# A change to a kernel

A Trainium2 kernel in raw Bass. Each change is traced through the code before it is run; then its result is given, and at the end why.

## The inputs

From the reference program:

~~~python
D_MODEL = 1024
BATCH = 1
SEQ = 256
DEPTH = 2
DEC_BATCH = 8
DEC_SEQ = 4
PAST_LEN = 2048
PAGE_SIZE = 128
HEAD_DIM = 64
MIX_WIDTH = D_MODEL
A_GROUPS = ((128, 1), (512, 4), (2048, 16))
A_HEADS_PER_GROUP = 2
A_HEADS = A_HEADS_PER_GROUP * len(A_GROUPS)
A_WIDTH = A_HEADS * HEAD_DIM
B_WIDTH = (MIX_WIDTH - A_WIDTH) // 2
C_WIDTH = MIX_WIDTH - A_WIDTH - B_WIDTH
C_HEADS = C_WIDTH // HEAD_DIM
CONV_WIDTH = 3
CHUNK = 128
BAND_BLOCK = 128
N_BUCKETS = 32
REL_MAX_DIST = 2048
PEER_HEADS = 8
N_KEYS = 128
N_EXPERTS = N_KEYS * N_KEYS
D_KEY = 256
TOPK_HALF = 16
TOPK = 16
PEER_BLOCK = 256
EPS = 1e-6
NEG = -1e30
SCALE = HEAD_DIM ** -0.5
IN_COLS = 3 * A_WIDTH + 3 * B_WIDTH + 2 * C_WIDTH
IN_SPLITS = (A_WIDTH, 2 * A_WIDTH, 3 * A_WIDTH, 3 * A_WIDTH + B_WIDTH, 3 * A_WIDTH + 2 * B_WIDTH,
             3 * A_WIDTH + 3 * B_WIDTH, 3 * A_WIDTH + 3 * B_WIDTH + C_WIDTH)
kernel_name = 'hymba_dilated_conv_gmlp_peer_step'
_drawn_inputs = setup_inputs
def setup_inputs(seed: int = 0) -> dict:
    key = jax.random.key(seed)
    ks = jax.random.split(key, 24)
    f32 = jnp.float32
    def nrm(k, shape, scale):
        return jax.random.normal(k, shape, f32) * scale
    return {
        'x_prompt': nrm(ks[0], (BATCH, SEQ, D_MODEL), 1.0),
        'x_sample': nrm(ks[1], (DEC_BATCH, DEC_SEQ, D_MODEL), 1.0),
        'cache_a_kv_w128': nrm(ks[2], (DEPTH, DEC_BATCH, min(A_GROUPS[0][0], PAST_LEN), 2, A_HEADS_PER_GROUP, HEAD_DIM), 1.0),
        'cache_a_kv_w512': nrm(ks[3], (DEPTH, DEC_BATCH, min(A_GROUPS[1][0], PAST_LEN), 2, A_HEADS_PER_GROUP, HEAD_DIM), 1.0),
        'cache_a_kv_w2048': nrm(ks[4], (DEPTH, DEC_BATCH, min(A_GROUPS[2][0], PAST_LEN), 2, A_HEADS_PER_GROUP, HEAD_DIM), 1.0),
        'state_b_conv': nrm(ks[5], (DEPTH, DEC_BATCH, CONV_WIDTH - 1, B_WIDTH), 1.0),
        'rel_bias': nrm(ks[6], (N_BUCKETS, A_HEADS), 0.5),
        'norm_mix': 1.0 + nrm(ks[7], (DEPTH, D_MODEL), 0.05),
        'w_in': nrm(ks[8], (DEPTH, D_MODEL, IN_COLS), D_MODEL ** -0.5),
        'q_norm': 1.0 + nrm(ks[9], (DEPTH, HEAD_DIM), 0.05),
        'k_norm': 1.0 + nrm(ks[10], (DEPTH, HEAD_DIM), 0.05),
        'conv_w': nrm(ks[11], (DEPTH, CONV_WIDTH, B_WIDTH), CONV_WIDTH ** -0.5),
        'c_v_norm': 1.0 + nrm(ks[12], (DEPTH, C_HEADS, HEAD_DIM), 0.05),
        'c_ws': nrm(ks[13], (DEPTH, C_HEADS, CHUNK, CHUNK), CHUNK ** -0.5),
        'c_bs': 1.0 + nrm(ks[14], (DEPTH, C_HEADS, CHUNK), 0.1),
        'w_out': nrm(ks[15], (DEPTH, MIX_WIDTH, D_MODEL), MIX_WIDTH ** -0.5),
        'norm_ffn': 1.0 + nrm(ks[16], (DEPTH, D_MODEL), 0.05),
        'peer_wq': nrm(ks[17], (DEPTH, D_MODEL, PEER_HEADS * D_KEY), D_MODEL ** -0.5),
        'peer_k1': nrm(ks[18], (DEPTH, N_KEYS, D_KEY // 2), (D_KEY // 2) ** -0.5),
        'peer_k2': nrm(ks[19], (DEPTH, N_KEYS, D_KEY // 2), (D_KEY // 2) ** -0.5),
        'peer_u': nrm(ks[20], (DEPTH, N_EXPERTS, D_MODEL), D_MODEL ** -0.5),
        'peer_v': nrm(ks[21], (DEPTH, N_EXPERTS, D_MODEL), 0.25),
    }
def setup_inputs(seed=0):
    import zlib
    import numpy as np
    out = dict(_drawn_inputs(seed))
    spreads = {}
    factors = {'q_norm': 5.394}
    for name, (base, spread) in spreads.items():
        noise = np.random.default_rng([zlib.crc32(name.encode()), seed]).standard_normal(out[name].shape)
        drawn = base * np.exp(spread * noise) if base else spread * noise
        out[name] = __import__('jax').numpy.asarray(drawn.astype(out[name].dtype))
    for name, factor in factors.items():
        out[name] = (out[name] * factor).astype(out[name].dtype)
    return out
~~~

## The kernel

This version passes the check below. Parts that the changes do not touch are left out, as marked.

~~~python
from contextlib import ExitStack
import numpy as np
import concourse.bass as bass
from concourse import mybir
F32 = mybir.dt.float32
U32 = mybir.dt.uint32
ACT = mybir.ActivationFunctionType
ALU = mybir.AluOpType
AX = mybir.AxisListType
P = 128
D = 1024
DEPTH = 2
SEQ = 256
NB, NT = 8, 4
NS = NB * NT
TOKENS = SEQ + NS
TILES = 3
ROWS = (P, P, NS)
T0 = (0, P, 2 * P)
HD = 64
GROUPS = ((128, 1), (512, 4), (2048, 16))
NG = len(GROUPS)
HEADS = 2 * NG
AW = HEADS * HD
BW = (D - AW) // 2
CW = D - AW - BW
CH = CW // HD
IN_COLS = 3 * AW + 3 * BW + 2 * CW
KCH = D // P
# ... lines 30 to 44 left out
N_BUCKETS = 32
# ... lines 46 to 52 left out
TOP = 16
# ... lines 54 to 70 left out
PITCH = 384
# ... lines 72 to 77 left out
def slot_table():
    slot, before, use, count, last = [], [], [], [0] * SLOTS, [None] * SLOTS
    at = 0
# ... lines 81 to 93 left out
        last[j] = n
# ... lines 95 to 102 left out
def shape_constants():
# ... lines 104 to 134 left out
    ident = np.zeros((P, 2, P), np.float32)
# ... lines 136 to 138 left out
    means = np.zeros((P, 2, P), np.float32)
# ... lines 140 to 142 left out
    sixteen = np.tile(np.arange(TOP, dtype=np.float32), (P, 1))
# ... lines 144 to 147 left out
def trunk(nc, io):
    ctx = ExitStack()
    with ctx:
        def sb(name, shape, dt=F32):
            return ctx.enter_context(nc.sbuf_tensor(name, shape, dt))
        def sem(name):
            return ctx.enter_context(nc.semaphore(name))
# ... lines 155 to 160 left out
        sbias = sb("sbias", [NS, HEADS, P + NS])
        ident2 = sb("ident2", [P, 2, P])
        means = sb("means", [P, 2, P])
        sixteen = sb("sixteen", [P, TOP])
        relb = sb("relb", [N_BUCKETS + 1, HEADS])
        junk = sb("junk", [P, D])
        arena = sb("arena", [P, 16384])
# ... lines 168 to 171 left out
        gains = sb("gains", [P, DEPTH, 2 * KCH + 2])
        gcv = sb("gcv", [P, DEPTH, CW])
        cwt = sb("cwt", [P, DEPTH, 3, 3])
        brow = sb("brow", [CH, DEPTH, P])
        cst = sb("cst", [P, DEPTH, 3, 2 * NB])
        ktt = sb("ktt", [P, DEPTH, 2, NK])
        wmt = sb("wmt", [P, DEPTH, CH, P])
        wss = sb("wss", [NS, DEPTH, CH, NS])
        pick_head = sb("pick_head", [CH, CH, HD])
        rs = sb("rs", [P, TOKENS])
        eps = sb("eps", [P, 1])
        hcv = sb("hcv", [P, TILES, CH])
        crt = sb("crt", [P, 3, 2 + 2 * NB])
        nmax = sb("nmax", [P, HEADS])
        nall = sb("nall", [P, 2])
        dmax = sb("dmax", [P, HEADS])
        esum = sb("esum", [P, HEADS])
        part = sb("part", [P, HEADS])
        total = sb("total", [P, 2])
        share = sb("share", [P, HEADS])
# ... lines 192 to 213 left out
        ring = [arena[:, 2 * D * j:2 * D * (j + 1)] for j in range(8)]
        ring += [flat_yt[:, 0:2 * D], flat_w[:, 0:2 * D], flat_w[:, 2 * D:4 * D], flat_qf[:, 0:2 * D], flat_qf[:, 2 * D:4 * D]]
        at = 0
        def take(n):
            nonlocal at
            at += n
            return arena[:, at - n:at]
        raw = take(6 * TOKENS).rearrange("p (j n) -> p j n", j=6)
        sqb = take(6 * TOKENS).rearrange("p (j n) -> p j n", j=6)
        tok = take(TILES * TOK).rearrange("p (i n) -> p i n", i=TILES)
        qt = take(NG * TOKENS).rearrange("p (g n) -> p g n", g=NG)
        kt = take(NG * TOKENS).rearrange("p (g n) -> p g n", g=NG)
        lgp = take(2 * HEADS * 2 * P).rearrange("p (a h n) -> p a h n", a=2, h=HEADS)
        lgs = take(HEADS * (P + NS)).rearrange("p (h n) -> p h n", h=HEADS)
        zt = take(3 * (SEQ + 2)).rearrange("p (c n) -> p c n", c=3)
# ... lines 229 to 241 stand in the diff
        kq = cand[:, 0:NT * AW].rearrange("p (t n) -> p t n", t=NT)
        qbs = [scores[:, 0:NT * AW].rearrange("p (t n) -> p t n", t=NT), flat_xn[:, 0:NT * AW].rearrange("p (t n) -> p t n", t=NT)]
        pt1 = flat_xn[:, NT * AW:NT * AW + 12 * P].rearrange("p (s n) -> p s n", s=12)
# ... lines 245 to 251 stand in the diff
        cother = flat_qf[0:NS, 3400:3400 + P + NS]
        relw = cand[0:N_BUCKETS + 1, 0:HEADS * P].rearrange("p (h n) -> p h n", h=HEADS)
        relt = cand[0:N_BUCKETS + 1, 1024:1024 + HEADS * P].rearrange("p (h n) -> p h n", h=HEADS)
        bank = [ctx.enter_context(nc.psum_tensor(f"bank{i}", [P, 512], F32)) for i in range(8)]
        lg_ps = {1: (((0, 2), bank[4][:, 0:512]), ((1, 3), bank[5][:, 0:512]), ((4,), bank[6][:, 0:256]), ((5,), bank[7][:, 0:256])),
                 0: (((0, 2, 4), bank[3][:, 0:384]), ((1, 3, 5), bank[4][:, 0:384]))}
        new_ps = [bank[b][0:NS, 0:NG * NS].rearrange("p (h n) -> p h n", h=NG) for b in (7, 3)]
        old_ps = [bank[b][0:NS, 0:3 * P].rearrange("p (h n) -> p h n", h=3) for b in (7, 3)]
        prob_banks = {1: (bank[5], bank[6], bank[7]), 0: (bank[3], bank[4])}
        ya_bank = {1: bank[6], 0: bank[5]}
        pts_ps = bank[6][:, 0:HEADS * NS].rearrange("p (h n) -> p h n", h=HEADS)
        pte_ps = bank[6][:, 256:256 + HEADS * NS].rearrange("p (h n) -> p h n", h=HEADS)
# ... lines 264 to 273 stand in the diff
        w_loaded = [sem("w_loaded0"), sem("w_loaded1")]
        sq_done, ms_ps, root_done, xt_done = sem("sq_done"), sem("ms_ps"), sem("root_done"), sem("xt_done")
        x_done, xs_ps, xs_done = sem("x_done"), sem("xs_ps"), sem("xs_done")
        in_ps, took_a, took_d = sem("in_ps"), sem("took_a"), sem("took_d")
        cv_sq, cv_mean, cv_root, vc_done = sem("cv_sq"), sem("cv_mean"), sem("cv_root"), sem("vc_done")
        qms_ps, qk_root, qk_done = sem("qms_ps"), sem("qk_root"), sem("qk_done")
        row_ps, row_copied, q_written = sem("row_ps"), sem("row_copied"), sem("q_written")
        k_in, v_in, q_in = [sem(f"k_in{j}") for j in range(4)], [sem(f"v_in{j}") for j in range(NB)], [sem(f"q_in{j}") for j in range(2)]
        kq_done, kq_summed, new_read = sem("kq_done"), sem("kq_summed"), sem("new_read")
        logit_ps, max_done, exp_done, prob_done = sem("logit_ps"), sem("max_done"), sem("exp_done"), sem("prob_done")
        probt_ps, probt_done, ya_ps, ya_done = sem("probt_ps"), sem("probt_done"), sem("ya_ps"), sem("ya_done")
        pnew_ps, pnew_done, pv_done, yas_done, yb_done = sem("pnew_ps"), sem("pnew_done"), sem("pv_done"), sem("yas_done"), sem("yb_done")
        rows_out, shift_out, y_out, conv_kept = sem("rows_out"), sem("shift_out"), sem("y_out"), sem("conv_kept")
        h_ps, h_done, hsq_done, hms_ps, hroot_done, ht_done = (
            sem("h_ps"), sem("h_done"), sem("hsq_done"), sem("hms_ps"), sem("hroot_done"), sem("ht_done"))
        xn_ps, xn_done = sem("xn_ps"), sem("xn_done")
        qf_ps, qf_done = sem("qf_ps"), sem("qf_done")
        wq_loaded = [sem(f"wq_loaded{c}") for c in range(2, N_Q)]
        score_ps, score_done, pick_done, gexp_done, idx_done, gate_done = (
            sem("score_ps"), sem("score_done"), sem("pick_done"), sem("gexp_done"), sem("idx_done"), sem("gate_done"))
        row_in = [sem(f"row_in{j}") for j in range(SLOTS)]
        dot_done, diag_done, v_used = sem("dot_done"), sem("diag_done"), sem("v_used")
        N_ROWS = 2 + NG * NT + 2 + 1
        ident = ident2[:, 0, :]
# ... lines 298 to 304 left out
        def ms_bank(i):
            return bank[(2, 0, 7)[i]]
        def wq_home(chunk):
            return ring[chunk] if chunk < N_Q - 1 else flat_xn[:, D:3 * D]
        def out_bank(name):
            return bank[OUTS.index(name) % 3]
        def by_act(l, name):
            return len(BY_ACT) * l + BY_ACT.index(name) + 1
        def by_dve(l, name):
            return len(BY_DVE) * l + BY_DVE.index(name) + 1
# ... lines 315 to 330 stand in the diff
                    if which in ("A", "B"):
                        dst, src = wring[:, c % 2, 0:KCH * TOK_W], io["w_tok"][l, 0 if which == "A" else 1]
                    else:
                        dst, src = wring[:, c % 2, 0:KCH * PAIR], io["w_col"][l, which]
                elif c < N_IN + N_OUT:
# ... lines 336 to 338 left out
                sp.dma_start(dst, src).then_inc(w_loaded[c % 2], 16)
            def load_q(l, chunk):
                sp.dma_start(wq_home(chunk), io["peer_wq"][l, chunk]).then_inc(wq_loaded[chunk - 2], 16)
            load_w(0, 0)
            load_w(0, 1)
            for l in range(DEPTH):
                sp.dma_start(gcv[:, l, :], io["c_v_norm"].rearrange("l h d -> l (h d)")[l].partition_broadcast(P)).then_inc(small_loaded, 16)
                sp.dma_start(brow[:, l, :], io["c_bs"][l]).then_inc(small_loaded, 16)
                sp.dma_start(cwt[:, l, 0:2, :], io["conv_cols"][l, 0:2 * P].rearrange("(c p) j -> p c j", p=P)).then_inc(small_loaded, 16)
                sp.dma_start(cwt[0:64, l, 2, :], io["conv_cols"][l, 2 * P:BW]).then_inc(small_loaded, 16)
                sp.dma_start(cst[:, l, 0:2, :], io["state_cols"][l, 0:2 * P].rearrange("(c p) j -> p c j", p=P)).then_inc(small_loaded, 16)
                sp.dma_start(cst[0:64, l, 2, :], io["state_cols"][l, 2 * P:BW]).then_inc(small_loaded, 16)
                sp.dma_start(ktt[:, l, :, :], io["key_cols"][l]).then_inc(small_loaded, 16)
            for l in range(DEPTH):
                if l:
                    sp.wait_ge(v_used, COLS * (l - 1) + LAST_WRING + 1)
                    load_w(l, 0)
                    load_w(l, 1)
                for c in range(2, N_IN + 2):
                    sp.wait_ge(in_ps, len(OUTS) * l + IN_DONE[c - 2])
                    load_w(l, c)
                for c in range(N_IN + 2, N_W):
                    sp.wait_ge(h_ps, 8 * l + 2 * (c - 2 - N_IN + 1))
                    load_w(l, c)
                    if c == N_IN + 2:
                        sp.wait_ge(rows_out, 16 * N_ROWS * (l + 1))
# ... lines 365 to 367 left out
            for i in range(TILES):
                sp.wait_ge(x_done, 3 * (DEPTH - 1) + i + 1)
                if i < 2:
                    sp.dma_start(io["y_prompt"][0, i * P:(i + 1) * P], xn[:, i, :]).then_inc(y_out, 16)
                else:
                    sp.dma_start(io["y_sample"].rearrange("b t d -> (b t) d"), xn[0:NS, 2, :]).then_inc(y_out, 16)
            sp.wait_ge(y_out, 48)
            sp.wait_ge(shift_out, 16 * 3 * NB * DEPTH)
# ... lines 376 to 390 stand in the diff
            def load_k(l, b):
                pool.dma_start(kc[:, b % 4], io["cache_rows"][l, b, 0]).then_inc(k_in[b % 4], 16)
            def load_v(l, b):
                pool.dma_start(vc[b], io["cache_rows"][l, b, 1]).then_inc(v_in[b], 16)
            def load_q(b):
                pool.dma_start(qbs[b % 2], qrows.rearrange("(b t) n -> b t n", t=NT)[b].partition_broadcast(P)).then_inc(q_in[b % 2], 16)
            for l in range(0, DEPTH):
                if l:
                    pool.wait_ge(v_used, COLS * l)
                else:
                    pool.wait_ge(bias_sample, 1)
                for b in range(4):
                    load_k(l, b)
                if l == 0:
                    pool.wait_ge(mask_loaded, 16 * DEPTH * (1 + NB))
                    pool.affine_select(out=wmt[:, :, :, :].rearrange("p l h n -> p (l h) n"), in_=wmt[:, :, :, :].rearrange("p l h n -> p (l h) n"),
                                       pattern=[[0, DEPTH * CH], [1, P]], compare_op=ALU.is_ge, fill=0.0, base=0, channel_multiplier=-1)
                    pool.affine_select(out=wss[:, :, :, :].rearrange("p l h n -> p (l h) n"), in_=wss[:, :, :, :].rearrange("p l h n -> p (l h) n"),
                                       pattern=[[0, DEPTH * CH], [1, NS]], compare_op=ALU.is_ge, fill=0.0, base=0,
# ... lines 410 to 435 left out
                for g, (win, _) in enumerate(GROUPS):
                    for t in range(NT):
                        pool.dma_start(out_s[g].rearrange("l b r k h d -> l b r k (h d)")[l, :, win - NT + t],
                                       kvn[t:NS:NT, :, g * P:g * P + P]).then_inc(rows_out, 16)
# ... lines 440 to 443 left out
                for n in range(COLS):
# ... lines 445 to 452 left out
                        pool.wait_ge(qf_ps, 16 * l + 2 * j + 2)
                    elif j == FIRST_QF:
                        pool.wait_ge(score_ps, NP * (l + 1))
                    pool.indirect_dma_start(
                        out=ring[j], out_offset=None, in_=io["peer_uv"],
# ... lines 458 to 468 stand in the diff
                a.wait_ge(ms_ps, 3 * l + i + 1)
                a.activation(rs[:, cols_of(i)], ms_bank(i)[:, 0:ROWS[i]], ACT.Sqrt, bias=eps[:, 0:1]).then_inc(root_done, 1)
            def y_copy(l, i):
                b0 = 4 + 2 * (i % 2)
                a.wait_ge(v_used, COLS * l + GROUP * TILE_END[i])
                for half in range(2):
                    last = a.activation(xn[0:ROWS[i], i, 512 * half:512 * half + 512], bank[b0 + half][0:ROWS[i], :], ACT.Copy)
                last.then_inc(x_done, 1)
            def xs_copy(l, i):
                r = ROWS[i]
                if i < 2:
                    for half in range(2):
                        a.wait_ge(xs_ps, 6 * (l - 1) + 2 * i + half + 1)
                        last = a.activation(xr[:, 4 * half:4 * half + 4, cols_of(i)], bank[2 * i + half][:, :].rearrange("p (c n) -> p c n", c=4), ACT.Copy)
                else:
                    a.wait_ge(xs_ps, 6 * l)
                    last = a.activation(xr[:, :, cols_of(i)], bank[6][:, 0:KCH * NS].rearrange("p (c n) -> p c n", c=KCH), ACT.Copy)
                a.drain()
                norm_square(l, i)
            def tok_out(l, name):
# ... lines 489 to 492 left out
                if name[0] == "A":
                    a.activation(vals[0:r, 0:TOK_W], b[0:r, 0:TOK_W], ACT.Copy).then_inc(took_a, 1)
                else:
                    a.activation(vals[0:r, TOK_W:AW], b[0:r, 0:AW - TOK_W], ACT.Copy)
                    a.activation(tok[0:r, i, AW:TOK], b[0:r, AW - TOK_W:TOK_W], ACT.Gelu_apprx_tanh).then_inc(took_a, 1)
            def cv_squares(l, tiles):
                a.drain()
                for i in tiles:
                    last = a.activation(sqv[0:ROWS[i], i, :], tok[0:ROWS[i], i, AW:TOK], ACT.Square)
# ... lines 502 to 506 left out
            def qk_out(l, j):
# ... lines 508 to 510 left out
                a.activation(raw[:, j, :], b[:, 0:TOKENS], ACT.Copy)
                a.activation(sqb[:, j, :], b[:, 0:TOKENS], ACT.Square).then_inc(took_a, 1)
            def qk_sqrt(l, j):
                a.wait_ge(qms_ps, 6 * l + j + 1)
                a.activation(sqb[:, j, :], bank[ms_of[j]][:, 0:TOKENS], ACT.Sqrt, bias=eps[:, 0:1]).then_inc(qk_root, 1)
            def col_out(l, name, dst, func=ACT.Copy):
                w = dst.shape[0]
                a.wait_ge(in_ps, len(OUTS) * l + OUTS.index(name) + 1)
                a.activation(dst, out_bank(name)[0:w, 0:TOKENS], func).then_inc(took_a, 1)
            def exps(l, slot, n, rows, logits):
                a.wait_ge(max_done, 3 * l + slot + 1)
                a.activation(share[0:rows, :], dmax[0:rows, :], ACT.Exp)
                for h in range(HEADS):
# ... lines 524 to 526 left out
            def prob_copy(l, slot, q):
                a.wait_ge(probt_ps, 3 * l + slot + 1)
                blocks = HEADS * (q + 1)
                for j, b in enumerate(prob_banks[q]):
                    k = min(4, blocks - 4 * j)
                    last = a.activation((pt0 if q == 0 else pt1)[:, 4 * j:4 * j + k, :],
                                        b[:, 0:k * P].rearrange("p (s n) -> p s n", s=k), ACT.Copy)
                last.then_inc(probt_done, 1)
            def ya_copy(l, slot, q):
                a.wait_ge(ya_ps, 2 * l + slot + 1)
                a.activation(yt[:, 0:3, q * P:q * P + P],
                             ya_bank[q][:, 0:384].rearrange("p (g n) -> p g n", g=NG), ACT.Copy).then_inc(ya_done, 1)
            def shift(l, b):
                for (win, _), src, dst in zip(GROUPS, ("cache_a_kv_w128", "cache_a_kv_w512", "cache_a_kv_w2048"),
                                              ("kvs128", "kvs512", "kvs2048")):
                    s_ = io[src].rearrange("l b r k h d -> l b (r k h d)")[l, b, NT * 256:win * 256]
                    d_ = io[dst].rearrange("l b r k h d -> l b (r k h d)")[l, b, 0:(win - NT) * 256]
# ... lines 544 to 547 left out
            def xn_copy(l, i):
                b0 = (4, 6, 2)[i]
                a.wait_ge(xn_ps, 3 * l + i + 1)
                for half in range(2):
                    last = a.activation(xn[:, i, 512 * half:512 * half + 512], bank[b0 + half][:, :], ACT.Copy)
                last.then_inc(xn_done, 1)
            def qf_copy(l, chunk, j):
                a.wait_ge(qf_ps, 16 * l + 2 * chunk + j + 1)
                a.activation(qf[:, 2 * chunk + j, :], bank[2 * (chunk % 2) + j][:, 0:TOKENS], ACT.Copy).then_inc(qf_done, 1)
            def weigh(l, b):
                c0, c1 = GROUP * b, GROUP * b + GROUP
                w = P if tile_of(b) < 2 else NS
                mask = ident2[:, 0 if tile_of(b) < 2 else 1, 0:w]
# ... lines 561 to 565 left out
                for n in range(c0, c1):
                    a.activation(weight[:, n:n + 1], act[:, n:n + 1], ACT.Copy, scale=gate[:, n:n + 1])
# ... lines 568 to 570 left out
                for n in range(c0, c1):
                    a.activation(diag[:, n % 16, 0:w], mask, ACT.Copy, scale=weight[:, n:n + 1]).then_inc(diag_done, 1)
            def score_copy(l, p):
# ... lines 574 to 577 left out
                a.activation(scores[:, c0:c1], bank[score_bank[p]][:, 0:c1 - c0], ACT.Copy).then_inc(score_done, 1)
            def gate_exp(l, p):
                a.wait_ge(pick_done, NP * l + p + 1)
                _, h0, heads = PARTS[p]
                a.activation(ts[:, h0:h0 + heads, :], ts[:, h0:h0 + heads, :], ACT.Exp).then_inc(gexp_done, 1)
            for l in range(0, DEPTH):
                if l == 0:
                    for i in range(TILES):
# ... lines 586 to 594 stand in the diff
                    tok_out(l, "A0")
                    xs_copy(l, 2)
                    tok_out(l, "A1")
                    norm_root(l, 2)
                tok_out(l, "B0")
                tok_out(l, "B1")
# ... lines 601 to 611 left out
                a.activation(qrow, bank[6][0:NS, 0:AW], ACT.Copy).then_inc(row_copied, 1)
# ... lines 613 to 623 left out
                a.activation(kvn[:, 0, :], bank[6][0:NS, 0:AW], ACT.Copy).then_inc(row_copied, 1)
                shift(l, 1)
                exps(l, 0, 2 * P, P, lgp[:, 1])
# ... lines 627 to 629 left out
                a.activation(xbt[0:64, 2, :], out_bank("T1")[0:64, 0:TOKENS], ACT.Copy)
                a.activation(gu[64:128, 0, :], out_bank("T1")[64:128, 0:TOKENS], ACT.Gelu_apprx_tanh).then_inc(took_a, 1)
                exps(l, 1, P, P, lgp[:, 0])
                prob_copy(l, 0, 1)
                a.wait_ge(in_ps, len(OUTS) * l + OUTS.index("T2") + 1)
                a.activation(gt[0:64, 2, :], out_bank("T2")[64:128, 0:TOKENS], ACT.Copy).then_inc(took_a, 1)
# ... lines 636 to 648 left out
                a.activation(pts[:, :, :], pts_ps, ACT.Copy)
                a.activation(pte[0:NS, :, :], pte_ps[0:NS], ACT.Copy).then_inc(probt_done, 1)
                a.wait_ge(pnew_ps, l + 1)
                a.activation(pnew[:, :, :], pnew_sum, ACT.Copy).then_inc(pnew_done, 1)
# ... lines 653 to 657 left out
                a.activation(rs[:, :], bank[3][:, 0:TOKENS], ACT.Sqrt, bias=eps[:, 0:1]).then_inc(hroot_done, 1)
# ... lines 659 to 688 left out
                        if b == TILE_END[i] + 5 and l + 1 < DEPTH:
                            xs_copy(l + 1, i)
                        if b == TILE_END[i] + 9 and l + 1 < DEPTH:
                            norm_root(l + 1, i)
            y_copy(DEPTH - 1, 2)
# ... lines 694 to 714 stand in the diff
                v.reciprocal(rs[:, c], rs[:, c])
                v.drain()
                for k in range(KCH):
                    last = v.scalar_tensor_tensor(out=xt[:, k, c], in0=xr[:, k, c], scalar=gains[:, l, k:k + 1], in1=rs[:, c],
                                                  op0=ALU.mult, op1=ALU.mult)
                last.then_inc(xt_done, 1)
            def cv_means(l, n, tiles):
                v.wait_ge(cv_sq, 2 * l + n)
                for i in tiles:
                    v.tensor_reduce(hcv[0:ROWS[i], i, :], sqv[0:ROWS[i], i, :].rearrange("p (h d) -> p h d", d=HD), AX.X, ALU.add)
                v.drain()
                h = hcv[0:ROWS[tiles[0]], tiles[0]:tiles[-1] + 1, :]
                v.tensor_scalar(h, h, 1.0 / HD, EPS, ALU.mult, ALU.add).then_inc(cv_mean, 1)
            def cv_apply(l, n, tiles):
# ... lines 729 to 732 left out
                for i in tiles:
                    r = ROWS[i]
                    c = tok[0:r, i, AW:TOK].rearrange("p (h d) -> p h d", d=HD)
                    v.tensor_tensor(c, c, hcv[0:r, i, :].unsqueeze(2).broadcast_to([r, CH, HD]), ALU.mult)
                v.drain()
                for i in tiles:
                    r = ROWS[i]
                    last = v.tensor_tensor(tok[0:r, i, AW:TOK], tok[0:r, i, AW:TOK], gcv[0:r, l, :], ALU.mult)
                last.then_inc(vc_done, 1)
            def qk_apply(l, j):
# ... lines 743 to 745 left out
                g = gains[:, l, 2 * KCH + j // 3:2 * KCH + j // 3 + 1]
                v.scalar_tensor_tensor(out=(kt if j > 2 else qt)[:, j % 3, :], in0=raw[:, j, :], scalar=g, in1=sqb[:, j, :],
                                       op0=ALU.mult, op1=ALU.mult).then_inc(qk_done, 1)
            def key_dots(l, b):
# ... lines 750 to 752 left out
                v.tensor_tensor(kq[:, :, P:AW].rearrange("p t (g n) -> p t g n", g=2), q[:, :, P:AW].rearrange("p t (g n) -> p t g n", g=2),
                                kc[:, b % 4, 0:8, :].rearrange("p (g t) n -> p t g n", g=2), ALU.mult)
                v.tensor_tensor(kq[:, :, 0:P], q[:, :, 0:P], kc[:, b % 4, 8, :].unsqueeze(1).broadcast_to([P, NT, P]), ALU.mult).then_inc(kq_done, 1)
                v.drain()
                v.tensor_reduce(lgt[:, :, b * NT:b * NT + NT].rearrange("p h t -> p t h"),
                                kq[:, :, :].rearrange("p t (h d) -> p t h d", d=HD), AX.X, ALU.add)
                v.drain()
            def read_logits(l, q):
                n = P * (q + 1)
                for heads, b in lg_ps[q]:
                    k = len(heads)
                    hs = slice(heads[0], heads[-1] + 1, 2)
                    v.scalar_tensor_tensor(out=lgp[:, q, hs, 0:n], in0=b.rearrange("p (h n) -> p h n", h=k),
                                           scalar=SCALE, in1=toep[:, hs, 2 * P - n:2 * P], op0=ALU.mult, op1=ALU.add)
# ... lines 767 to 777 left out
            def softmax_share(l, slot, n, rows, logits):
# ... lines 779 to 790 left out
                v.tensor_tensor(lg, lg, part[0:rows, :].unsqueeze(2).broadcast_to([rows, HEADS, n]), ALU.mult).then_inc(prob_done, 1)
            def conv_in(l, ch, name):
# ... lines 793 to 797 left out
                v.tensor_tensor(zs[0:w, ch, :, 2:6], b[0:w, SEQ:TOKENS].rearrange("p (b t) -> p b t", b=NB),
                                xbt[0:w, ch, SEQ:TOKENS].rearrange("p (b t) -> p b t", b=NB), ALU.mult).then_inc(took_d, 1)
# ... lines 800 to 872 left out
            def route_pick(l, p):
# ... lines 874 to 880 left out
                v.tensor_tensor(ts_, ts_, gmax[:, 0:heads].unsqueeze(2).broadcast_to([P, heads, TOP]), ALU.subtract).then_inc(pick_done, 1)
# ... lines 882 to 888 left out
                for key, buf in ((0, sc), (1, ca)):
                    v.tensor_tensor(buf.rearrange("p (n a) -> p n a", a=TOP), sixteen[:, :].unsqueeze(1).broadcast_to([P, heads * TOP, TOP]),
                                    tabf[:, key, ps].unsqueeze(2).broadcast_to([P, heads * TOP, TOP]), ALU.is_equal)
                v.drain()
                for key, buf in ((0, sc), (1, ca)):
                    hot = buf.rearrange("p (h k a) -> p h k a", h=heads, k=TOP)
                    for h in range(heads):
                        v.tensor_tensor(hot[:, h], hot[:, h], f4[:, h, key, :].unsqueeze(1).broadcast_to([P, TOP, TOP]), ALU.mult)
                v.drain()
                for key, buf in ((0, sc), (1, ca)):
                    v.tensor_reduce(pos[:, key, ps], buf.rearrange("p (n a) -> p n a", a=TOP), AX.X, ALU.add)
                v.drain()
                v.scalar_tensor_tensor(out=eidx[:, ps], in0=pos[:, 0, ps], scalar=float(NK), in1=pos[:, 1, ps],
                                       op0=ALU.mult, op1=ALU.add)
                v.drain()
                v.tensor_scalar(idx[:, COL0[p]:COL0[p] + heads * TOP], eidx[:, ps], layer0[:, :], None, ALU.add).then_inc(idx_done, 1)
            def route_gate(l, p):
# ... lines 906 to 908 left out
                v.tensor_reduce(gsum[:, 0:heads], ts_, AX.X, ALU.add)
# ... lines 910 to 912 left out
                v.tensor_tensor(gate[:, COL0[p]:COL0[p] + heads * TOP].rearrange("p (h k) -> p h k", h=heads), ts_,
                                gsum[:, 0:heads].unsqueeze(2).broadcast_to([P, heads, TOP]), ALU.mult).then_inc(gate_done, 1)
            def dots(l, b):
                i = tile_of(b)
                for n in range(GROUP * b, GROUP * b + GROUP):
                    j = SLOT_OF[n]
                    v.wait_ge(row_in[j], 16 * (USES[j] * l + USE[n]))
# ... lines 920 to 934 stand in the diff
                qk_apply(l, 0)
                qk_apply(l, 1)
                qk_apply(l, 2)
                qk_apply(l, 3)
                key_dots(l, 0)
# ... lines 940 to 944 left out
                for j in range(2):
                    last = v.scalar_tensor_tensor(out=lgs[0:NS, j:HEADS:2, P:P + NS], in0=new_ps[j],
                                                  scalar=SCALE, in1=sbias[:, j:HEADS:2, P:P + NS], op0=ALU.mult, op1=ALU.add)
# ... lines 948 to 953 left out
                softmax_max(l, 0, 2 * P, P, lgp[:, 1])
                conv_in(l, 0, "gc0")
                key_dots(l, 2)
                softmax_share(l, 0, 2 * P, P, lgp[:, 1])
# ... lines 958 to 960 left out
                softmax_max(l, 1, P, P, lgp[:, 0])
                key_dots(l, 3)
                softmax_share(l, 1, P, P, lgp[:, 0])
# ... lines 964 to 971 left out
                for i in range(TILES):
                    mixed(l, i)
                v.wait_ge(logit_ps, 4 * l + 4)
                for j in range(2):
                    v.scalar_tensor_tensor(out=lgs[0:NS, 3 * j:3 * j + 3, 0:P], in0=old_ps[j],
                                           scalar=SCALE, in1=sbias[:, 3 * j:3 * j + 3, 0:P], op0=ALU.mult, op1=ALU.add)
# ... lines 978 to 982 left out
                v.tensor_tensor(yt[:, 3:5, :], acc[:, 0:2, :], gt[:, 0:2, :], ALU.mult)
                v.tensor_tensor(yt[0:64, 5, :], acc[0:64, 2, :], gt[0:64, 2, :], ALU.mult).then_inc(yb_done, 1)
                v.wait_ge(pnew_done, l + 1)
                v.wait_ge(pv_done, l + 1)
                for h in range(2):
                    r = slice(64 * h, 64 * h + 64)
                    last = v.tensor_tensor(yt[r, 0:3, SEQ:TOKENS], pv_sum[r, :, h, :], pnew[r, :, :], ALU.add)
                last.then_inc(yas_done, 1)
                for j in range(KCH):
                    v.wait_ge(h_ps, 8 * l + j + 1)
                    v.tensor_tensor(xr[:, j, :], bank[j % 3][:, 0:TOKENS], xr[:, j, :], ALU.add).then_inc(h_done, 1)
# ... lines 994 to 996 left out
                for k in range(KCH):
                    v.scalar_tensor_tensor(out=xt[:, k, :], in0=xr[:, k, :], scalar=gains[:, l, KCH + k:KCH + k + 1], in1=rs[:, :],
                                           op0=ALU.mult, op1=ALU.mult).then_inc(ht_done, 1)
# ... lines 1000 to 1016 left out
                        if b == GATE_AFTER[p]:
                            route_gate(l, p)
                    for i in range(2):
                        if b == TILE_END[i] + 11 and l + 1 < DEPTH:
                            norm_apply(l + 1, i)
# ... lines 1022 to 1037 stand in the diff
                    last = pe.matmul(ms_bank(i)[:, 0:ROWS[i]], means[:, 0, :], xt[:, k, cols_of(i)], start=(k == 0), stop=(k == KCH - 1))
                last.then_inc(ms_ps, 1)
            def turn_x(l, i):
                r = ROWS[i]
                pe.wait_ge(x_done, 3 * (l - 1) + i + 1)
                for half in range(2):
                    for c in range(4):
                        k = 4 * half + c
                        o = bank[2 * i + half][:, c * P:(c + 1) * P] if i < 2 else bank[6][:, k * NS:(k + 1) * NS]
                        last = pe.transpose(o, xn[0:r, i, k * P:(k + 1) * P], ident[0:r, 0:r])
# ... lines 1048 to 1056 left out
            def out(l, name):
# ... lines 1058 to 1066 left out
                else:
                    j = CHUNKS[c][1].index(name)
                    w = wring[:, c % 2, 0:KCH * PAIR].rearrange("p (k n) -> p k n", k=KCH)
                    for k in range(KCH):
                        last = pe.matmul(b[:, 0:TOKENS], w[:, k, j * P:(j + 1) * P], xt[:, k, :], start=(k == 0), stop=(k == KCH - 1))
                last.then_inc(in_ps, 1)
            def qk_mean(l, j):
# ... lines 1074 to 1076 left out
                pe.matmul(bank[ms_of[j]][:, 0:TOKENS], means[:, 1, :], sqb[:, j, :], start=True, stop=True).then_inc(qms_ps, 1)
            def sample_rows(l, n):
# ... lines 1079 to 1081 left out
                for g in range(NG):
                    last = pe.transpose(bank[6][0:NS, g * P:(g + 1) * P], (qt if n == 1 else kt)[:, g, SEQ:TOKENS], ident)
                last.then_inc(row_ps, 1)
            def new_logits(l):
                pe.wait_ge(qk_done, 6 * (l + 1))
                for h in (0, 2, 4, 1, 3, 5):
                    r = slice(64 * (h % 2), 64 * (h % 2) + 64)
                    last = pe.matmul(new_ps[h % 2][:, h // 2, :], qt[r, h // 2, SEQ:TOKENS], kt[r, h // 2, SEQ:TOKENS], start=True, stop=True)
# ... lines 1090 to 1134 left out
            def score(l, p):
                o = bank[score_bank[p]]
                i, h0, heads = PARTS[p]
                if i == 2:
                    for q in range(4):
                        for j in range(4):
                            last = pe.matmul(o[NS * q:NS * q + NS, j * P:(j + 1) * P], qf[:, 4 * q + j, SEQ:TOKENS], ktt[:, l, j % 2, :],
# ... lines 1142 to 1147 left out
            def queries(l, chunk, j, ks=range(KCH)):
# ... lines 1149 to 1155 left out
                for k in ks:
                    if chunk == 0 and j == 0:
                        pe.wait_ge(ht_done, 8 * l + k + 1)
                    last = pe.matmul(bank[2 * (chunk % 2) + j][:, 0:TOKENS], w[:, k, j * P:j * P + P], xt[:, k, :],
# ... lines 1160 to 1162 left out
            def token_rows(l, i):
                b0 = (4, 6, 2)[i]
                for k in range(KCH):
                    o = bank[b0 + k // 4][:, k % 4 * P:(k % 4 + 1) * P]
                    if i < 2:
                        last = pe.transpose(o, xt[:, k, cols_of(i)], ident)
                    else:
                        for q in range(4):
                            last = pe.matmul(o[NS * q:NS * q + NS, :], xt[:, k, cols_of(i)], ident, start=True, stop=True)
                last.then_inc(xn_ps, 1)
            def open_y(l, i):
# ... lines 1174 to 1176 left out
                for k in range(KCH):
                    pe.matmul(bank[b0 + k // 4][0:ROWS[i], k % 4 * P:(k % 4 + 1) * P], xr[:, k, cols_of(i)], ident, start=(k % 4 == 0), stop=False)
            def add_rows(l, n, i, last_one):
                b0, r = 4 + 2 * (i % 2), ROWS[i]
                pe.wait_ge(diag_done, COLS * l + n + 1)
                for half in range(2):
                    last = pe.matmul(bank[b0 + half][0:r, :], diag[:, n % 16, 0:r], ring[SLOT_OF[n]][:, D + 512 * half:D + 512 * half + 512],
                                     start=False, stop=last_one)
                last.then_inc(v_used, 1)
            for l in range(0, DEPTH):
                if l == 0:
                    for i in range(TILES):
                        norm_mean(l, i)
                    pe.wait_ge(xt_done, 3)
                else:
                    pe.wait_ge(xt_done, 3 * l + 2)
                out(l, "A0")
                if l:
                    turn_x(l, 2)
# ... lines 1196 to 1202 stand in the diff
                out(l, "q1")
                out(l, "q2")
                qk_mean(l, 0)
                qk_mean(l, 1)
                out(l, "k0")
                qk_mean(l, 2)
# ... lines 1209 to 1241 left out
                for h in range(HEADS):
                    last = pe.transpose(old_ps[h // 3][:, h % 3, :], lgt[:, h, :], ident)
# ... lines 1244 to 1246 left out
                for h in range(HEADS):
                    pe.transpose(pts_ps[:, h, :], lgs[0:NS, h, 0:P], ident[0:NS, 0:NS])
                    last = pe.transpose(pte_ps[0:NS, h, :], lgs[0:NS, h, P:P + NS], ident[0:NS, 0:NS])
                last.then_inc(probt_ps, 1)
                pe.wait_ge(probt_done, 3 * l + 3)
                for h in range(HEADS):
                    r = slice(64 * (h % 2), 64 * (h % 2) + 64)
                    last = pe.matmul(pnew_sum[r, h // 2, :], kvn[:, 1, h * HD:h * HD + HD], pte[0:NS, h, :], start=True, stop=True)
                last.then_inc(pnew_ps, 1)
                for b in range(NB):
                    pe.wait_ge(v_in[b], 16 * (l + 1))
                    r = slice(b * NT, b * NT + NT)
# ... lines 1259 to 1344 left out
def laid_out(inputs):
# ... lines 1346 to 1354 left out
    gains = np.concatenate([columns(inputs["norm_mix"]), columns(inputs["norm_ffn"]), qk], axis=2)
# ... lines 1356 to 1396 left out
    io = {name: nc.dram_tensor(name, a.shape, F32, kind="ExternalInput").ap() for name, a in arrays.items()}
    for name, shape in _OUTS:
        io[name] = nc.dram_tensor(name, shape, F32, kind="ExternalOutput").ap()
# ... lines 1400 to 1402 left out
~~~

## The check

Each version is built for the chip and then run in the instruction-level simulator with its race detector on. The run must end, and the outputs must be finite and agree with the reference within bounds. A version can fail by a data race, a semaphore race, a deadlock, NaN or inf, wrong values, a read of memory that it has not written, or a refusal by the build. The simulator fills memory that was never written with NaN and refuses most reads of bytes that still belong to an earlier tile. The race detector takes semaphore waits and drains, with what follows from them, as order. Queue order serves between TensorE's matmuls and transposes, except in the row-tile case below; on another engine it does not order a compute instruction's write after an earlier compute instruction's read, whatever the distance. It also counts as data races, when nothing orders them, two engines on one PSUM bank and 32-partition quadrant, reads included; two matmuls from different row tiles of one tiling mode into one bank and quadrant; and two Pool instructions in which different Q7 cores both read or both write the same 16 partitions, the cores being counted from each operand's start partition. A wait on an engine's compute instruction covers its earlier compute instructions. Most reads of SBUF or PSUM bytes last written under another tensor's name are refused, padding included.

## Change 1, to the kernel above

~~~diff
--- before.py
+++ after.py
@@ -229,13 +229,13 @@
         zs = take(3 * NB * 6).rearrange("p (c b t) -> p c b t", c=3, b=NB)
         xbt = take(3 * TOKENS).rearrange("p (c n) -> p c n", c=3)
         gt = take(3 * TOKENS).rearrange("p (c n) -> p c n", c=3)
+        sqv = arena[:, at - 3 * TOKENS:at - 3 * TOKENS + TILES * CW].rearrange("p (i n) -> p i n", i=TILES)
         gu = take(3 * TOKENS).rearrange("p (c n) -> p c n", c=3)
         lgt = take(HEADS * NS).rearrange("p (h n) -> p h n", h=HEADS)
         pts = take(HEADS * NS).rearrange("p (h n) -> p h n", h=HEADS)
         pte = take(HEADS * NS).rearrange("p (h n) -> p h n", h=HEADS)
         pnew = take(NG * NS).rearrange("p (g n) -> p g n", g=NG)
         acc = xbt
-        sqv = lgp[:, 0, :, :].rearrange("p h n -> p (h n)")[:, 0:TILES * CW].rearrange("p (i n) -> p i n", i=TILES)
         kc = flat_qf[:, 0:4 * 9 * P].rearrange("p (s c n) -> p s c n", s=4, c=9)
         vc_low = arena[:, 0:3 * 9 * P].rearrange("p (s c n) -> p s c n", s=3, c=9)
         vc = [vc_low[:, b] for b in range(3)] + [cand[:, 0:9 * P].rearrange("p (c n) -> p c n", c=9)] + [kc[:, b] for b in range(4)]
@@ -245,7 +245,7 @@
         pt0 = flat_diag[:, 0:6 * P].rearrange("p (s n) -> p s n", s=6)
         kvn = flat_diag[0:NS, 6 * P:12 * P].rearrange("p (k n) -> p k n", k=2)
         qrow = flat_diag[0:NS, 12 * P:15 * P]
-        wide = arena[:, 0:HEADS * PITCH].rearrange("p (h n) -> p h n", h=HEADS)
+        wide = lgp[:, :, :, :].rearrange("p a h n -> p (a h n)")[:, 0:HEADS * PITCH].rearrange("p (h n) -> p h n", h=HEADS)
         cprompt = flat_qf[0:N_BUCKETS + 1, 0:NG * PITCH].rearrange("p (g n) -> p g n", g=NG)
         csample = flat_qf[0:N_BUCKETS + 1, 1200:1200 + NG * NT * (P + NS)].rearrange("p (g t n) -> p g t n", g=NG, t=NT)
         cturn = flat_qf[0:N_BUCKETS + 1, 3200:3200 + NT * NS]
@@ -264,10 +264,11 @@
         pnew_sum = bank[7][:, 0:NG * NS].rearrange("p (g n) -> p g n", g=NG)
         pv_sum = bank[3][:, 0:NG * NS * 2].rearrange("p (g h n) -> p g h n", g=NG, h=2)
         ms_of = (3, 4, 5, 3, 4, 5)
+        bias_bank = (3, 4, 5, 6, 7, 3)
         score_bank = (6, 7, 6, 7, 6, 0, 1, 2, 3, 7)
         skew = nc.dram_tensor("skew", (HEADS, P, PITCH), F32, kind="Internal").ap()
         qrows = nc.dram_tensor("qrows", (NS, AW), F32, kind="Internal").ap()
-        x_loaded, const_loaded, wss_clear, small_loaded = sem("x_loaded"), sem("const_loaded"), sem("wss_clear"), sem("small_loaded")
+        x_loaded, const_loaded, set_done, small_loaded = sem("x_loaded"), sem("const_loaded"), sem("set_done"), sem("small_loaded")
         mask_loaded, mix_ready = sem("mask_loaded"), sem("mix_ready")
         rel_ready, bias_ps, bias_wide, bias_sample = sem("rel_ready"), sem("bias_ps"), sem("bias_wide"), sem("bias_sample")
         skew_written, toep_loaded = sem("skew_written"), sem("toep_loaded")
@@ -315,16 +316,9 @@
         block = ctx.enter_context(nc.Block())
         @block.sync
         def _(sp):
-            sp.dma_start(relb[0:N_BUCKETS, :], io["rel_bias"]).then_inc(const_loaded, 16)
-            sp.dma_start(cprompt, io["c_prompt"]).then_inc(const_loaded, 16)
-            sp.dma_start(cturn, io["c_turn"]).then_inc(const_loaded, 16)
-            sp.dma_start(csample, io["c_sample"].rearrange("p (g t n) -> p g t n", g=NG, t=NT)).then_inc(const_loaded, 16)
-            sp.dma_start(cother, io["c_other"]).then_inc(const_loaded, 16)
-            sp.dma_start(ident2[:, :, :], io["c_ident"].rearrange("p (a n) -> p a n", a=2)).then_inc(const_loaded, 16)
-            sp.dma_start(means[:, :, :], io["c_means"].rearrange("p (a n) -> p a n", a=2)).then_inc(const_loaded, 16)
-            sp.dma_start(sixteen[:, :], io["c_sixteen"]).then_inc(const_loaded, 16)
+            sp.dma_start(means[:, :, :], io["c_means"].rearrange("p (a n) -> p a n", a=2)).then_inc(x_loaded, 16)
             sp.dma_start(xr[:, :, :], io["x_cols"]).then_inc(x_loaded, 16)
-            sp.dma_start(gains[:, :, :], io["gain_cols"]).then_inc(small_loaded, 16)
+            sp.dma_start(gains[:, :, :], io["gain_cols"]).then_inc(x_loaded, 16)
             def load_w(l, c):
                 if c < N_IN:
                     which = CHUNKS[c][0]
@@ -376,15 +370,15 @@
             sp.wait_ge(rows_out, 16 * N_ROWS * DEPTH)
         @block.gpsimd
         def _(pool):
-            pool.wait_ge(bias_wide, 1)
-            pool.dma_start(skew.rearrange("h p n -> p h n"), wide[:, :, :]).then_inc(skew_written, 16)
             for l in range(DEPTH):
                 pool.dma_start(wmt[:, l, :, :], io["mix_cols"][l]).then_inc(mask_loaded, 16)
-            pool.wait_ge(wss_clear, 1)
+            pool.wait_ge(set_done, 1)
             for l in range(DEPTH):
                 for b in range(NB):
                     r = slice(b * NT, b * NT + NT)
                     pool.dma_start(wss[r, l, :, r], io["mix_cols"][l, 0:NT, :, 0:NT]).then_inc(mask_loaded, 16)
+            pool.wait_ge(bias_wide, HEADS)
+            pool.dma_start(skew.rearrange("h p n -> p h n"), wide[:, :, :]).then_inc(skew_written, 16)
             pool.wait_ge(skew_written, 16)
             pool.dma_start(toep[:, :, :], bass.AP(tensor=skew.tensor, offset=P - 1,
                                                   ap=[[PITCH - 1, P], [P * PITCH, HEADS], [1, 2 * P]])).then_inc(toep_loaded, 16)
@@ -458,11 +452,19 @@
                         in_offset=bass.IndirectOffsetOnAxis(ap=idx[:, n:n + 1], axis=0)).then_inc(row_in[j], 16)
         @block.scalar
         def _(a):
-            for h in range(HEADS):
-                a.wait_ge(bias_ps, h + 1)
-                last = a.activation(wide[:, h, :], bank[h][:, 0:PITCH], ACT.Copy)
-            last.then_inc(bias_wide, 1)
-            a.wait_ge(x_loaded, 16)
+            a.dma_start(relb[0:N_BUCKETS, :], io["rel_bias"]).then_inc(const_loaded, 16)
+            a.dma_start(ident2[:, :, :], io["c_ident"].rearrange("p (a n) -> p a n", a=2)).then_inc(const_loaded, 16)
+            a.dma_start(cprompt, io["c_prompt"]).then_inc(const_loaded, 16)
+            a.dma_start(cturn, io["c_turn"]).then_inc(const_loaded, 16)
+            a.dma_start(csample, io["c_sample"].rearrange("p (g t n) -> p g t n", g=NG, t=NT)).then_inc(const_loaded, 16)
+            a.dma_start(cother, io["c_other"]).then_inc(const_loaded, 16)
+            a.dma_start(sixteen[:, :], io["c_sixteen"]).then_inc(const_loaded, 16)
+            a.wait_ge(x_loaded, 48)
+            a.wait_ge(set_done, 1)
+            def bias_copy():
+                for h in range(HEADS):
+                    a.wait_ge(bias_ps, h + 1)
+                    a.activation(wide[:, h, :], bank[bias_bank[h]][:, 0:PITCH], ACT.Copy).then_inc(bias_wide, 1)
             def norm_square(l, i):
                 a.activation(xt[:, :, cols_of(i)], xr[:, :, cols_of(i)], ACT.Square).then_inc(sq_done, 1)
             def norm_root(l, i):
@@ -586,9 +588,9 @@
                         norm_square(l, i)
                     for i in range(TILES):
                         norm_root(l, i)
-                    a.wait_ge(skew_written, 16)
                     tok_out(l, "A0")
                     tok_out(l, "A1")
+                    bias_copy()
                 else:
                     y_copy(l - 1, 2)
                     a.drain()
@@ -694,21 +696,23 @@
         @block.vector
         def _(v):
             v.memset(relb[N_BUCKETS:N_BUCKETS + 1, :], 1.0)
-            v.memset(wss[:, :, :, :], 0.0).then_inc(wss_clear, 1)
             v.memset(eps[:, :], EPS)
             v.memset(layer0[:, :], 0.0)
-            v.drain()
-            v.wait_ge(const_loaded, 16 * 8)
-            v.tensor_copy(pick_head[:, :, :], ident[0:CH, 0:CH].unsqueeze(2).broadcast_to([CH, CH, HD]))
-            v.tensor_copy(relw, relb[:, :].unsqueeze(2).broadcast_to([N_BUCKETS + 1, HEADS, P]))
-            v.tensor_tensor(relt, relb[:, :].unsqueeze(2).broadcast_to([N_BUCKETS + 1, HEADS, P]),
-                            cturn.unsqueeze(1).broadcast_to([N_BUCKETS + 1, HEADS, P]), ALU.mult).then_inc(rel_ready, 1)
-            v.wait_ge(bias_ps, HEADS + 1)
-            for j in range(2):
-                last = v.tensor_tensor(sbias[:, 3 * j:3 * j + 3, :],
-                                       bank[6 + j][0:NS, 0:480].rearrange("p (h n) -> p h n", h=3),
-                                       cother.unsqueeze(1).broadcast_to([NS, 3, P + NS]), ALU.add)
-            last.then_inc(bias_sample, 1)
+            v.memset(wss[:, :, :, :], 0.0)
+            v.drain().then_inc(set_done, 1)
+            def bias_rows():
+                v.wait_ge(const_loaded, 16 * 7)
+                v.tensor_copy(relw, relb[:, :].unsqueeze(2).broadcast_to([N_BUCKETS + 1, HEADS, P]))
+                v.tensor_tensor(relt, relb[:, :].unsqueeze(2).broadcast_to([N_BUCKETS + 1, HEADS, P]),
+                                cturn.unsqueeze(1).broadcast_to([N_BUCKETS + 1, HEADS, P]), ALU.mult).then_inc(rel_ready, 1)
+                v.tensor_copy(pick_head[:, :, :], ident[0:CH, 0:CH].unsqueeze(2).broadcast_to([CH, CH, HD]))
+            def bias_add():
+                v.wait_ge(bias_ps, HEADS + 1)
+                for j in range(2):
+                    last = v.tensor_tensor(sbias[:, 3 * j:3 * j + 3, :],
+                                           bank[6 + j][0:NS, 0:480].rearrange("p (h n) -> p h n", h=3),
+                                           cother.unsqueeze(1).broadcast_to([NS, 3, P + NS]), ALU.add)
+                last.then_inc(bias_sample, 1)
             def norm_apply(l, i):
                 c = cols_of(i)
                 v.wait_ge(root_done, 3 * l + i + 1)
@@ -920,15 +924,18 @@
                     last = v.scalar_tensor_tensor(out=ring[j][:, 0:D], in0=ring[j][:, 0:D], scalar=1.0, in1=xn[:, i, :],
                                                   op0=ALU.mult, op1=ALU.mult, accum_out=hid[:, n:n + 1])
                 last.then_inc(dot_done, 1)
-            v.wait_ge(small_loaded, 16 * (1 + 7 * DEPTH))
             for l in range(0, DEPTH):
                 if l == 0:
                     for i in range(TILES):
                         norm_apply(l, i)
+                    bias_rows()
+                    v.wait_ge(small_loaded, 16 * 7 * DEPTH)
                 else:
                     norm_apply(l, 2)
                 cv_means(l, 1, (0, 1))
                 cv_apply(l, 1, (0, 1))
+                if l == 0:
+                    bias_add()
                 v.memset(zt[:, :, 0:2], 0.0)
                 v.tensor_copy(zs[:, 0:2, :, 0:2], cst[:, l, 0:2, :].rearrange("p c (b j) -> p c b j", b=NB))
                 v.tensor_copy(zs[0:64, 2, :, 0:2], cst[0:64, l, 2, :].rearrange("p (b j) -> p b j", b=NB))
@@ -1022,16 +1029,19 @@
                 v.tensor_scalar(layer0[:, :], layer0[:, :], float(NE), None, ALU.add)
         @block.tensor
         def _(pe):
-            pe.wait_ge(rel_ready, 1)
-            for h in range(HEADS):
-                pe.matmul(bank[h][:, 0:PITCH], relw[:, h, :], cprompt[:, h // 2, :], start=True, stop=True).then_inc(bias_ps, 1)
-            for h in range(HEADS):
-                o = bank[6 + h // 3][0:NS, (h % 3) * 160:(h % 3) * 160 + 160]
-                for t in range(NT):
-                    last = pe.matmul(o, relt[:, h, t * NS:t * NS + NS], csample[:, h // 2, t, :], start=(t == 0), stop=(t == NT - 1))
-            last.then_inc(bias_ps, 1)
-            pe.wait_ge(bias_sample, 1)
-            pe.wait_ge(bias_wide, 1)
+            def bias_prompt():
+                pe.wait_ge(rel_ready, 1)
+                for h in range(HEADS):
+                    if h == HEADS - 1:
+                        pe.wait_ge(bias_wide, 1)
+                    pe.matmul(bank[bias_bank[h]][:, 0:PITCH], relw[:, h, :], cprompt[:, h // 2, :], start=True, stop=True).then_inc(bias_ps, 1)
+            def bias_samples():
+                pe.wait_ge(bias_wide, HEADS)
+                for h in range(HEADS):
+                    o = bank[6 + h // 3][0:NS, (h % 3) * 160:(h % 3) * 160 + 160]
+                    for t in range(NT):
+                        last = pe.matmul(o, relt[:, h, t * NS:t * NS + NS], csample[:, h // 2, t, :], start=(t == 0), stop=(t == NT - 1))
+                last.then_inc(bias_ps, 1)
             def norm_mean(l, i):
                 pe.wait_ge(sq_done, 3 * l + i + 1)
                 for k in range(KCH):
@@ -1196,7 +1206,11 @@
                 out(l, "A1")
                 if l:
                     norm_mean(l, 2)
+                else:
+                    bias_prompt()
                 out(l, "B0")
+                if l == 0:
+                    bias_samples()
                 out(l, "B1")
                 pe.wait_ge(xt_done, 3 * l + 3)
                 out(l, "q0")
~~~

### Trace

1. The diff, in order.
 - `sqv` moves from `lgp[:, 0]` to the arena at the start of `gt`, `TILES * CW` columns wide.
 - `wide` moves from arena column 0 to `lgp`.
 - `bias_bank = (3, 4, 5, 6, 7, 3)` is new, and `wss_clear` becomes `set_done`.
 - SP: `means`, `xr` and `gains` now count on `x_loaded`. Seven constant loads leave this queue.
 - Pool: the mask and `wss` loads come first, then the wait `bias_wide >= HEADS` and the skew write.
 - ACT: issues the seven constant DMAs, waits `x_loaded >= 48` and `set_done >= 1`. `bias_copy` runs after "A1", and the `skew_written` wait is gone.
 - DVE: memsets, then a drain with `set_done`. `bias_rows` follows norm_apply and `bias_add` follows cv_apply. The `small_loaded` total changes.
 - PE: `bias_prompt` follows "A1" and `bias_samples` follows "B0". The waits `bias_sample >= 1` and `bias_wide >= 1` at the top are gone.

2. Arena layout. AW = 384, BW = CW = 320, TOK is taken as AW + CW = 704, TOKENS = 288.
 - raw 0..1728, sqb ..3456, tok ..5568, qt ..6432, kt ..7296.
 - lgp ..10368, lgs ..11328, zt ..12102, zs ..12246.
 - xbt ..13110, gt ..13974, gu ..14838.
 - `wide` takes 6*384 = 2304 of lgp's 3072 columns, so it is 7296..9600.
 - `sqv` is 960 wide and `gt` only 864, so `sqv` is 13110..14070 and spills 96 columns into `gu`.
 - There is no out-of-bounds access and no new allocation. Both views lie in tensor `arena`.

3. Does the spill damage `gu` or `gt`? Tile 2 of `sqv` is relative columns 640..960, with only `ROWS[2]` = 32 partitions. It covers `gt[0:32, 2, 64:288]` and `gu[0:32, 0, 0:96]`. The printed write to `gu` chunk 0 is `gu[64:128, 0, :]`, on other partitions, so the spill meets no live value there. Tiles 0 and 1 cover columns 0..640, that is `gt` chunks 0 and 1 and the first 64 columns of chunk 2.

4. Can a `gt` write precede or race the use of `sqv`?
 - `gt[0:64, 2, :]` is written from "T2" after `exps(l, 1, ...)`.
 - The call that squares tile 2 is left out. The old `sqv` lay in `lgp[:, 0]`, columns 0..960, which `read_logits(l, 0)` fills for `exps(l, 1)`. A tile 2 square between that fill and its last read would have destroyed logits.
 - The old placement therefore puts tile 2 either before that fill, hence before "T2", or after the last read of `lgp[:, 0]`. The second is possible only in unprinted lines, although `mixed(l, i)` wants normalised tile 2 soon.
 - For the ACT overwrite after the DVE read, `cv_means` reads `sqv` and increments `cv_mean`, and the root that ACT takes of `hcv` needs that increment. An ACT write to `gt` after the root is ordered.
 - The lines placing the gt0 and gt1 copies are left out, so a small residue stays open.

5. Layer 1 use of `sqv`. Columns 13110..14070 lie in ring slot 6 (12288..14336). ACT runs `y_copy(l - 1, 2)` first, which waits on `v_used` for the last tile's columns. Those PE reads follow the row DMAs and the dots. The slot is free.

6. `wide` in `lgp`, layer 0. ACT writes it in `bias_copy`, Pool waits `bias_wide >= HEADS` and reads it by DMA, then waits `skew_written >= 16` before loading `toep`. The next writer is `read_logits`, whose operand is `toep`. Its wait is in left-out lines, but it must follow `toep_loaded` to read the table at all. That wait implies the skew DMA has ended. The dropped ACT wait protected raw and sqb at columns 0..2304, which `wide` no longer covers.

7. Load counts.
 - `x_loaded` gets three DMAs, 48, and is waited in full.
 - `const_loaded` gets relb, ident2, cprompt, cturn, csample, cother and sixteen: seven, 112, which equals `16 * 7`.
 - `small_loaded` per layer gets gcv, brow, two cwt, two cst and ktt: seven, so `16 * 7 * DEPTH` = 224 matches.
 - No printed wait accepts a partial count, so mixed completions of several DMAs cannot satisfy one early. The Trainium skill's DMA page warns that a partial count says nothing about which bytes landed.

8. Who orders `means` and `gains` for their readers? PE reads `means` after `sq_done`, which ACT raises after `x_loaded >= 48`. DVE reads `gains` in norm_apply after `root_done`, also from ACT. Both follow transitively. `eps` is read by ACT after `set_done`, raised by a drain behind its memset. `gcv` and `cst` are first read after the `small_loaded` wait.

9. `ident2`, `sixteen` and `pick_head`. PE's printed layer 0 uses of `ident` begin at `sample_rows`, which needs `qt` from DVE `qk_done`, after the `const_loaded` wait. `pick_head` is now written after the instruction that raises `rel_ready`, so that semaphore no longer covers it. Its use in mixing comes with `tok` tiles, whose `vc_done` comes from a later DVE instruction and therefore covers it.

10. PSUM, first trip.
 - norm_mean uses banks 2, 0 and 7. ACT's read of bank 7 precedes `root_done`, then `xt_done >= 3`, on which PE waits before "A0". `bias_prompt` h = 4 into bank 7 is ordered.
 - h = 0..3 use banks 3, 4, 5 and 6, fresh.
 - h = 5 reuses bank 3 after `bias_wide >= 1`, ACT's copy of h = 0.
 - "A0" to "B1" rotate over banks 0..2, separate from these.

11. `bias_samples` waits `bias_wide >= 6`, so ACT has finished banks 6 and 7. DVE reads both in `bias_add` after `bias_ps >= 7`. Meanwhile PE writes banks 0..2 and, in `qk_mean`, banks 3, 4 and 5. ACT's last read of those was also covered by `bias_wide >= 6`.

12. With `pe.wait_ge(bias_sample, 1)` gone, can PE overwrite bank 6 during `bias_add`? `sample_rows(l, 1)` transposes all three `qt` groups. They come from `qk_apply` 0..2, which DVE runs after `bias_add`. The wait that makes `qt` valid covers the earlier DVE reads. Bank 7's `new_logits` waits `qk_done >= 6`. Both close, the first through its data need because its wait line is left out.

13. Deadlock walk.
 - DVE finishes three norm_apply, then raises `rel_ready`, needing only DMAs.
 - PE passes "A0" and "A1", runs h = 0..4, and waits `bias_wide` 1. ACT reaches `bias_copy` after copying "A0" and "A1", copies h = 0, and PE issues h = 5.
 - ACT reaches 6, PE does "B0", the sample matmuls and "B1". ACT copies B0 and B1 and squares. DVE cv_means runs, ACT takes the root, cv_apply follows, and `bias_ps` 7 is already on its way.
 - Pool waits `set_done`, `bias_wide` 6 and `bias_sample` 1, all raised without Pool. No cycle appears.

14. Scratch in `cand` and `flat_qf`. `relw` and `relt` sit in `cand`, and `key_dots` overwrites it after `bias_add`, which waited for the last matmul. `cprompt`, `csample`, `cturn` and `cother` sit in `flat_qf`, and `load_k` overwrites them after `bias_sample >= 1`, which covers PE through `bias_ps` 7 and DVE's own reads. The last csample column is 1200 + 1920 = 3120, below cturn at 3200.

15. Legality. Issuing these loads from ACT is a plain copy without cast, which the Trainium skill's DMA page allows on that queue. No Pool instruction touches PSUM. `wss` is cleared before `set_done`, then filled by Pool, as its wait requires.

16. Weighing. No printed line gives a fault. The riskiest new access is `sqv` over `gt`. It is closed by partition ranges for `gu`, and for `gt` by the ordering that the old `lgp[:, 0]` placement required together with the `cv_mean` wait. Next is bank 6 after `bias_add`, closed by the `qk_apply` order. The forecast is a pass, with the unprinted position of the tile 2 squares and `gt` copies as the remaining risk of a race or wrong values.

Verdict before the run: it passes the check (chance of passing: 82 in 100).

### Result

The version passed the check. It also gave the right result on a Trainium2 chip.

## Why change 1 passed

A near version failed with a data race:

~~~text
RaceCondition: Single-core race (core 0)
WRITE(arena) without proper synchronization with prior op READ(arena) that updates skew_written to 16, but this WRITE only waited on skew_written >= 0. The prior op is SDMA packets on SWDGE queue 0 (qPoolDynamic) engines 0,1,2,3,4,5,6,7,8,9,10,11,12,13,14,15 (#18 on engine 0).
Prior Instruction I-183 :  PL DMACopy wait:S[bias_wide]>=6 out=[dt.float32@skew_set:[[384, 128], [49152, 6], [1, 384]]] in=[dt.float32@arena_set+7296:[[16384, 128], [384, 6], [1, 384]]] queue=qPoolDynamic mode=Copy oob_is_err=True cce_op=AluOpType.bypass single_packet=False ant_dge_precooked=False  update:S[skew_written]+=16
[cut]
~~~

From that version to this one:

~~~diff
--- before.py
+++ after.py
@@ -230,4 +230,5 @@
         xbt = take(3 * TOKENS).rearrange("p (c n) -> p c n", c=3)
         gt = take(3 * TOKENS).rearrange("p (c n) -> p c n", c=3)
+        sqv = arena[:, at - 3 * TOKENS:at - 3 * TOKENS + TILES * CW].rearrange("p (i n) -> p i n", i=TILES)
         gu = take(3 * TOKENS).rearrange("p (c n) -> p c n", c=3)
         lgt = take(HEADS * NS).rearrange("p (h n) -> p h n", h=HEADS)
@@ -236,5 +237,4 @@
         pnew = take(NG * NS).rearrange("p (g n) -> p g n", g=NG)
         acc = xbt
-        sqv = lgp[:, 0, :, :].rearrange("p h n -> p (h n)")[:, 0:TILES * CW].rearrange("p (i n) -> p i n", i=TILES)
         kc = flat_qf[:, 0:4 * 9 * P].rearrange("p (s c n) -> p s c n", s=4, c=9)
         vc_low = arena[:, 0:3 * 9 * P].rearrange("p (s c n) -> p s c n", s=3, c=9)
~~~

The easiest break is the new `wide` at arena columns 7296 to 9600. Pool's skew DMA reads it after `bias_wide >= HEADS`, and the change drops ACT's `a.wait_ge(skew_written, 16)`. In the passing kernel `wide` began at column 0, over `raw` and part of `sqb`, and that wait protected it.

What keeps this version right is `sqv = arena[:, at - 3 * TOKENS:...]`, columns 13110 to 14070, clear of `wide`. The near version kept `sqv` at the start of `lgp[:, 0]`, columns 7296 to 8256, directly over it. There ACT would run `bias_copy()`, then "B0" and "B1", then square into `sqv`, with nothing printed that waits for the DMA.

The message fits: the prior read is the skew DMA from `arena_set+7296`, and the later write "only waited on skew_written >= 0". The write's instruction is cut off. It is likely `cv_squares` for tiles 0 and 1, since only `sqv` moved between the two versions.

The deciding rule comes from the message and from the Trainium skill's DMA page: a DMA is finished only at its full semaphore count. `bias_wide` orders the copy before the DMA, not a later write after it. The next `lgp` writer, `read_logits`, needs `toep`, which is loaded after `skew_written >= 16`; its own wait is not printed.

The trace in hindsight. The forecast was right. Steps 2 and 6 decided it: the recounted ranges put `wide` at 7296 to 9600 and `sqv` at 13110 to 14070, and the next `lgp` writer depends on `toep`. The trace never compared the old `sqv` with the new `wide`, so it missed why `sqv` moved. Step 16 ranked `sqv` over `gt` as the main risk instead of the skew DMA's read.

Step 4 rested on inference about the unprinted tile 2 squares and `gt` copies. Steps 6 and 12 leaned on left-out waits, inferred from data needs. The pass settles these doubts for the checker. The chip run gave the right result, which does not by itself prove the order.

To carry over. When a buffer that a DMA reads is moved within a shared arena and an engine's wait on that DMA is dropped, recompute the column ranges of every view over the new place. For each next writer, find what orders it after the DMA, such as a wait that reaches the DMA's full completion count, or show that the ranges are disjoint.
